# A change to a kernel

A Trainium2 kernel in raw Bass. Each change is traced through the code before it is run; then its result is given, and at the end why.

## The inputs

From the reference program:

~~~python
D_MODEL = 1024
BATCH = 1
SEQ = 512
DEPTH = 1
DEC_BATCH = 1
DEC_SEQ = 2048
PAST_LEN = 128
N_Q_HEADS = 8
N_KV_HEADS = 2
HEAD_DIM = 64
WINDOW = 128
ATTN_BLOCK = 128
GLA_HEADS = 4
GLA_HEAD_K = 64
GLA_HEAD_V = 128
GLA_GATE_RANK = 16
GLA_GATE_NORMALIZER = 16.0
GLA_CHUNK = 16
N_EXPERTS = 16
EXPERT_HIDDEN = 1024
CAPACITY_FACTOR = 2
NORM_EPS = 1e-6
ATTN_Q_WIDTH = N_Q_HEADS * HEAD_DIM
ATTN_KV_WIDTH = N_KV_HEADS * HEAD_DIM
GLA_KEY_WIDTH = GLA_HEADS * GLA_HEAD_K
GLA_VAL_WIDTH = GLA_HEADS * GLA_HEAD_V
IN_SPLITS = (ATTN_Q_WIDTH, ATTN_KV_WIDTH, ATTN_KV_WIDTH, GLA_KEY_WIDTH, GLA_KEY_WIDTH,
             GLA_VAL_WIDTH, GLA_VAL_WIDTH, GLA_GATE_RANK, GLA_GATE_RANK, D_MODEL, D_MODEL)
IN_WIDTH = (ATTN_Q_WIDTH + 2 * ATTN_KV_WIDTH + 2 * GLA_KEY_WIDTH + 2 * GLA_VAL_WIDTH
            + 2 * GLA_GATE_RANK + 2 * D_MODEL)
kernel_name = 'hybrid_swa_gla_ec_encoder'
~~~

The reference program's inputs, by name, type and shape:

~~~text
x_prompt: float32 [1, 512, 1024]
x_sample: float32 [1, 2048, 1024]
c_prompt: float32 [1, 1024]
c_sample: float32 [1, 1024]
w_ada: float32 [1, 1024, 6144]
b_ada: float32 [1, 6144]
norm_pre_mix: float32 [1, 1024]
norm_post_mix: float32 [1, 1024]
w_in: float32 [1, 1024, 4384]
attn_sink: float32 [1, 8]
gla_wa2_fwd: float32 [1, 16, 256]
gla_ba_fwd: float32 [1, 256]
gla_wa2_bwd: float32 [1, 16, 256]
gla_ba_bwd: float32 [1, 256]
gla_norm: float32 [1, 128]
w_branch_attn: float32 [1, 512, 1024]
w_branch_gla: float32 [1, 512, 1024]
w_out: float32 [1, 1024, 1024]
norm_pre_ffn: float32 [1, 1024]
norm_post_ffn: float32 [1, 1024]
w_router: float32 [1, 1024, 16]
w_gate_e: float32 [1, 16, 1024, 1024]
w_up_e: float32 [1, 16, 1024, 1024]
w_down_e: float32 [1, 16, 1024, 1024]
~~~

## The kernel

This version passes the check below. Parts that the changes do not touch are left out, as marked.

~~~python
from contextlib import ExitStack
import concourse.bass as bass
from concourse import mybir
from concourse.alu_op_type import AluOpType as ALU
ACT = mybir.ActivationFunctionType
AX = mybir.AxisListType.X
F32 = mybir.dt.float32
F32R = mybir.dt.float32r
# ... lines 9 to 14 stand in the diff
N_PROMPT, N_SAMPLE = 512, 2048
T = N_PROMPT + N_SAMPLE
BLK = 512
NB = T // BLK
TPB = BLK // P
NT = T // P
EPS = 1e-6
N_Q_HEADS, HEAD_DIM = 8, 64
ATTN_Q, ATTN_KV = 512, 128
GLA_K, GLA_V, RANK = 256, 512, 16
C_AQ, C_AK, C_AV = 0, 512, 640
C_GQ, C_GK, C_GV, C_GR = 768, 1024, 1280, 1792
C_GL, C_GA, C_GG = 2304, 2336, 3360
N_EXP, HID = 16, 1024
CAP_P, CAP_S = 2 * N_PROMPT // N_EXP, 2 * N_SAMPLE // N_EXP
CAP = CAP_P + CAP_S
WCH = 2048
def peeled(eng, n, body):
    body(0)
    if n > 2:
# ... lines 35 to 37 left out
def wait(eng, sem, value):
    if isinstance(value, int) and value <= 0:
        return
    eng.wait_ge(sem, value)
# ... lines 42 to 47 left out
class Mem:
# ... lines 49 to 54 left out
    def sb(self, name, shape, dt=F32):
        return self.stack.enter_context(self.nc.sbuf_tensor(f"{self.name}_{name}", shape, dt))
    def ps(self, name, shape, dt=F32):
        return self.stack.enter_context(self.nc.psum_tensor(f"{self.name}_{name}", shape, dt))
    def sem(self, name):
        self.sems.append(self.held.enter_context(self.nc.semaphore(f"{self.name}_{name}")))
        return self.sems[-1]
def clear_spent(pool, K):
    if K.spent is not None:
        for sem in K.spent.sems:
# ... lines 65 to 68 left out
    K.spent = M
# ... lines 70 to 74 left out
    K.ident = K.sb("ident", [P, P])
    K.a1 = K.sb("a1", [P, NB, KD])
    K.b1 = K.sb("b1", [P, NB, KD])
    K.a2 = K.sb("a2", [P, 2, KD])
    K.b2 = K.sb("b2", [P, 2, KD])
    K.cS = K.sb("cS", [P, KD, 2])
    K.neghalf = K.sb("neghalf", [P, 32])
    K.carried = K.sem("wait_carried")
    K.spent = None
    K.w_raw = K.sb("w_raw", [P, 2, WCH])
    K.h_raw = K.sb("h_raw", [P, 3, 2, BLK])
    K.h0_stored = K.sem("h0_stored")
    K.pa_w, K.gla_w = [K.sem(f"pa_w{i}") for i in range(2)], [K.sem(f"gla_w{i}") for i in range(2)]
    K.gla_h = [K.sem(f"gla_h{i}") for i in range(3)]
    K.mix_w, K.mix_a = [K.sem(f"mix_w{i}") for i in range(2)], [K.sem(f"mix_a{i}") for i in range(2)]
def load_pa_w(sp, I, K, m):
    wv = I["w_in"][0].rearrange("(k p) n -> p k n", p=P)
    name, sem = CHUNKS[m % len(CHUNKS)], K.pa_w[m % 2]
# ... lines 93 to 113 left out
def load_mix_w(sp, I, m, slot, sem):
# ... lines 115 to 119 left out
    else:
        wba = I["w_branch_attn"][0].rearrange("(h g d) n -> h d g n", h=2, d=HEAD_DIM)
        wbg = I["w_branch_gla"][0].rearrange("(k p) n -> p k n", p=P)
        cs = slice(m * P, (m + 1) * P)
        dst = slot[:, 0:KD * P].rearrange("p (k n) -> p k n", n=P)
        sp.dma_start(dst[0:HEAD_DIM, 0:4], wba[0, :, :, cs]).then_inc(sem, 16)
        sp.dma_start(dst[HEAD_DIM:P, 0:4], wba[1, :, :, cs]).then_inc(sem, 16)
        sp.dma_start(dst[:, 4:8], wbg[:, :, cs]).then_inc(sem, 32)
def load_mix_a(sp, K, S, b, i):
    o = S["oa" if i < 2 else "og"]
    src = o[2 * (i % 2):2 * (i % 2) + 2, :, b * BLK:(b + 1) * BLK].rearrange("c p n -> p c n")
    sp.dma_start(K.h_raw[:, i % 2], src).then_inc(K.mix_a[i % 2], 16)
def routing_memory(nc, K):
    K.gate1 = K.sb("gate1", [P, 2, D])
    K.logit = K.sb("logit", [P, NT, N_EXP])
    K.place = K.sb("place", [P, CAP_S], BF16)
    K.pos = K.sb("pos", [P, NT, N_EXP])
    K.vals = K.sb("vals", [P, NT, N_EXP, 5], BF16)
def phase_front(nc, K, I, S):
    CW, NCH = 256, 2 * D // 256
    with Mem(nc, "front") as M:
# ... lines 141 to 152 left out
        pa = [M.ps(f"pa{i}", [P, 2 * CW]) for i in range(NCH // 2)]
        pc = M.ps("pc", [P, 2, KD, 2])
        pt = [M.ps(f"pt{i}", [P, BLK]) for i in range(3)]
# ... lines 156 to 162 left out
        with nc.Block() as block:
            @block.sync
            def _(sp):
                wv = I["w_ada"][0].rearrange("(k p) n -> p k n", p=P)
                with nc.allow_non_contiguous_dma(reason="small vectors onto partitions"):
                    for g, c in enumerate((I["c_prompt"], I["c_sample"])):
# ... lines 169 to 175 left out
                for i in range(4):
                    sp.wait_ge(s_ha, i + 1)
                    sp.wait_ge(s_hd, i + 1)
                    src = K.h_raw[:, i] if i < 3 else h67[:]
                    sp.dma_start(S["hT"][0][:, 2 * i * BLK:2 * (i + 1) * BLK],
                                 src.rearrange("p k n -> p (k n)")).then_inc(K.h0_stored, 16)
            @block.gpsimd
            def _(pool):
# ... lines 184 to 188 left out
                pool.affine_select(out=K.ident[:], in_=K.ident[:], compare_op=ALU.not_equal, fill=1.0,
                                   base=0, pattern=[[-1, P]], channel_multiplier=1).then_inc(s_id, 1)
                pool.affine_select(out=eye[:], in_=eye[:], compare_op=ALU.not_equal, fill=1.0,
                                   base=0, pattern=[[-1, 2], [-32, 4]], channel_multiplier=1).then_inc(s_id, 1)
# ... lines 193 to 195 left out
            def _(act):
                def pair(m):
                    act.wait_ge(s_chunk, 2 * m + 2)
                    act.copy(row[:, m], pa[m][:]).then_inc(s_row, 1)
# ... lines 200 to 218 left out
            def _(pe):
# ... lines 220 to 254 left out
            def _(dve):
# ... lines 256 to 260 left out
                dve.tensor_reduce(pick[:], eye[:], AX, ALU.add).then_inc(s_eye, 1)
                dve.wait_ge(s_sq, 1)
                dve.tensor_scalar(ss[:], ss[:], 1.0 / D, EPS, ALU.mult, ALU.add).then_inc(s_ms, 1)
# ... lines 264 to 269 left out
                dve.tensor_tensor(col[:], pc[:], bT[:].unsqueeze(3).broadcast_to([P, 2, KD, 2]), ALU.add).then_inc(s_v, 1)
                dve.wait_ge(s_v, 1)
                for n in range(NB):
                    g = min(n, 1)
                    dve.scalar_tensor_tensor(out=K.a1[:, n], in0=col[:, 1, :, g], scalar=1.0, in1=norm[:],
                                             op0=ALU.add, op1=ALU.mult)
# ... lines 276 to 278 left out
                for k in range(1, KD, 2):
                    dve.wait_ge(s_t, k + 1)
                    dve.tensor_scalar(hT[k], bank[k][:], K.a1[:, 0, k:k + 1], K.b1[:, 0, k:k + 1],
                                      ALU.mult, ALU.add).then_inc(s_hd, 1)
        done(K, M)
CHUNKS = ["kv", "q01", "q23", "l", "gq", "gk", "gv0", "gv1", "gr01", "gr23"]
# ... lines 285 to 288 left out
NU = len(BLOCK_UNITS)
# ... lines 290 to 323 left out
def phase_proj_attn(nc, K, I, S):
    NH, KV, HD, W = N_Q_HEADS, 2, HEAD_DIM, 3 * P
# ... lines 326 to 328 left out
    NCH = len(CHUNKS)
# ... lines 330 to 333 left out
    with Mem(nc, "pa") as M:
# ... lines 335 to 342 left out
        vT, rank = soft[:, 0], (soft[0:2 * RANK, 1], soft[0:2 * RANK, 2])
# ... lines 344 to 364 left out
        p_t = [M.ps(f"p_t{n}", [P, BLK]) for n in range(KV)]
        p_o = M.ps("p_o", [P, BLK])
        s_c, s_z = M.sem("consts_loaded"), M.sem("wa2_zeroed")
        s_wa, s_g = M.sem("wa2_split"), M.sem("rank_low_half")
# ... lines 369 to 383 left out
        K.pa_tail = K.sem("pa_tail_stored")
# ... lines 385 to 410 left out
        with nc.Block() as block:
            @block.sync
            def _(sp):
# ... lines 414 to 459 left out
            def _(act):
# ... lines 461 to 571 left out
                for b in range(NB):
                    for j, (kind, i, c) in enumerate(BLOCK_UNITS):
# ... lines 574 to 577 left out
                        last = j == NU - 1
# ... lines 579 to 604 left out
            def _(dve):
                def split_w(m):
                    dve.wait_ge(s_whi, m + 1)
                    n = width(m)
                    low = w_hi[:, m % 2, :, n:2 * n] if CHUNKS[m % NCH] == "l" else w_lo[:, m % 2, :, 0:n]
# ... lines 610 to 726 left out
            def _(pool):
# ... lines 728 to 730 left out
                pool.affine_select(out=bias[:], in_=bias[:], compare_op=ALU.is_ge, fill=FAR, base=0,
                                   pattern=[[0, NH], [1, W]], channel_multiplier=-1).then_inc(s_tab, 1)
                pool.wait_ge(s_tab, 1)
                pool.affine_select(out=bias[:], in_=bias[:], compare_op=ALU.is_ge, fill=FAR, base=2 * P,
                                   pattern=[[0, NH], [-1, W]], channel_multiplier=1).then_inc(s_tab, 1)
# ... lines 736 to 811 left out
            def _(pe):
# ... lines 813 to 831 left out
                def scores(x):
# ... lines 833 to 836 left out
                    tok = t % TPB * P
# ... lines 838 to 887 left out
                for b in range(NB):
                    for j, (kind, i, c) in enumerate(BLOCK_UNITS):
# ... lines 890 to 914 left out
                        elif kind == "gv":
                            s = c % 2
                            tiles = range(i % 2 * 2, i % 2 * 2 + 2)
                            cs, nc_ = slice(0, 256), 256
                            for r, t in enumerate(tiles):
                                if r == len(tiles) // 2 and (b, j) in MID:
                                    step(MID[b, j])
                                ts = slice(t * P, (t + 1) * P)
# ... lines 923 to 925 left out
                        else:
                            s = c % 2
                            col = 1 if kind == "v" else i % 2
                            cs = slice(col * P, (col + 1) * P)
# ... lines 930 to 947 left out
def phase_gla(nc, K, I, S):
# ... lines 949 to 957 left out
    with Mem(nc, "gla") as M:
        L = M.sb("L", [P, 2, 4, P + 1])
        B = M.sb("B", [P, 2, 4, P + 1])
        keep = M.sb("keep", [P, 4, P + 1])
# ... lines 962 to 964 left out
        X = M.sb("X", [P, 2, 2, NLEV + 2, 2, P])
# ... lines 966 to 972 left out
        on = M.sb("on", [P, 2, 4, HV])
# ... lines 974 to 984 left out
        p_g = M.ps("p_g", [P, 2, 2, 2, P])
# ... lines 986 to 1013 left out
        K.og_tail = K.sem("og_tail_stored")
# ... lines 1015 to 1022 left out
        def nth(t, per):
# ... lines 1024 to 1059 left out
        with nc.Block() as block:
# ... lines 1061 to 1074 left out
            def _(sp):
# ... lines 1076 to 1181 left out
            def _(dve):
# ... lines 1183 to 1351 left out
            def _(act):
# ... lines 1353 to 1431 left out
            def _(pool):
# ... lines 1433 to 1489 left out
            def _(pe):
# ... lines 1491 to 1605 left out
def phase_mix(nc, K, I, S):
# ... lines 1607 to 1609 left out
    with Mem(nc, "mix") as M:
# ... lines 1611 to 1635 left out
        s_g, s_sg = [M.sem(f"gate_loaded{i}") for i in range(3)], M.sem("gate")
# ... lines 1637 to 1644 left out
        K.last_xn_stored = K.sem("last_xn_stored")
        s_row, s_add, s_gate = M.sem("rows_spread"), M.sem("gate_biased"), M.sem("gate_made")
        s_x1st, s_xnst = K.sem("x1_stored"), K.sem("xn_stored")
        K.x1_stored, K.xn_stored = s_x1st, s_xnst
# ... lines 1649 to 1688 left out
        with nc.Block() as block:
            @block.sync
            def _(sp):
# ... lines 1692 to 1706 left out
                def load_x(b, t):
# ... lines 1708 to 1711 left out
                    if b == 0:
                        sp.wait_ge(s_gate, 2)
                        src = I["x_prompt"][0][t * P:(t + 1) * P, :]
                    else:
                        at = (b - 1) * BLK + t * P
                        src = I["x_sample"][0][at:at + P, :]
# ... lines 1718 to 1730 left out
                def load_rows():
                    for g in range(2):
                        sp.dma_start(K.gate1[:, g], S["ada"][g:g + 1, 0:D].broadcast_to([P, D])).then_inc(s_row, 16)
                    sp.dma_start(x[:], I["b_ada"][:, 2 * D:3 * D].broadcast_to([P, D])).then_inc(s_row, 16)
                    sp.dma_start(K.h_raw[:, 2].rearrange("p c n -> p (c n)"),
                                 I["norm_post_mix"].broadcast_to([P, D])).then_inc(s_row, 16)
# ... lines 1737 to 1758 left out
                for t in range(TPB):
                    n = LAST * TPB + t
                    sp.wait_ge(s_xn, n + 1)
                    sp.dma_start(S["xn"][n * P:(n + 1) * P, :], xn_of(LAST, t)).then_inc(K.last_xn_stored, 16)
            @block.scalar
            def _(act):
                def split(g):
# ... lines 1766 to 1773 left out
                    act.copy(w_hi[:, g % WB, 0:n], w_raw[g % RAW][:, 0:n]).then_inc(s_whi, 1)
                def split_a(b, i):
# ... lines 1776 to 1778 left out
                    act.copy(a_hi[:, 2 * i:2 * i + 2], a_raw[:, i % 2]).then_inc(s_ahi, 1)
                def gate(g):
                    if g >= NB * KD:
                        return
                    act.wait_ge(s_g[g % 3], 16 * (g // 3 + 1))
                    act.activation(sg[:, g % 3], sg[:, g % 3], ACT.Sigmoid).then_inc(s_sg, 1)
                def evict(b, n, t):
# ... lines 1786 to 1791 left out
                    act.copy(mix[:, t, n * 512:(n + 1) * 512], bank(u)[:]).then_inc(s_ra, 1)
# ... lines 1793 to 1805 left out
                def post_b(b, t):
                    for i in range(2):
# ... lines 1808 to 1810 left out
                        act.copy(xT[:, 4 * i:4 * i + 4], p_x[i][:]).then_inc(s_te, 1)
                def keep_hi(g):
# ... lines 1813 to 1815 left out
                    act.copy(m_hi[:, g % KD], sg[:, g % 3, 0]).then_inc(s_mhi, 1)
# ... lines 1817 to 1851 left out
            def _(dve):
                def split(g):
# ... lines 1854 to 1857 left out
                    dve.tensor_tensor(w_lo[:, g % WB, 0:n], w_raw[g % RAW][:, 0:n], w_hi[:, g % WB, 0:n].bitcast(F32),
                                      ALU.subtract).then_inc(s_wlo, 1)
                def split_a(b, i):
                    dve.wait_ge(s_ahi, b * 4 + i + 1)
                    dve.tensor_tensor(a_lo[:, 2 * i:2 * i + 2], a_raw[:, i % 2], a_hi[:, 2 * i:2 * i + 2].bitcast(F32),
                                      ALU.subtract).then_inc(s_alo, 1)
                def merge(b, c):
# ... lines 1865 to 1871 left out
                    dve.tensor_tensor(sg[:, g % 3, 0], sg[:, g % 3, 0], sg[:, g % 3, 1], ALU.add).then_inc(s_mg, 1)
                def keep_lo(g):
                    dve.wait_ge(s_mhi, g + 1)
                    dve.tensor_tensor(m_lo[:, g % KD], sg[:, g % 3, 0], m_hi[:, g % KD].bitcast(F32),
                                      ALU.subtract).then_inc(s_mlo, 1)
# ... lines 1877 to 1883 left out
                def keep_logits(b, t):
# ... lines 1885 to 1887 left out
                    dve.scalar_tensor_tensor(out=K.logit[:, n], in0=K.logit[:, n], scalar=r2[:, t:t + 1], in1=rb[:, group(b)],
                                             op0=ALU.mult, op1=ALU.add).then_inc(s_le, 1)
# ... lines 1890 to 1898 left out
                def turn_bias(g):
                    wait(dve, s_r, 3 * g)
                    dve.tensor_copy(xT[:], K.b2[:, g].unsqueeze(2).broadcast_to([P, KD, P])).then_inc(s_r, 1)
# ... lines 1902 to 1908 left out
                for b in range(NB):
                    for m in range(NM):
# ... lines 1911 to 1913 left out
                        if b == 0 and m == 1:
                            dve.tensor_reduce(pick, K.ident[:].rearrange("p (j i) -> p i j", j=4)[:, 0:N_EXP], AX, ALU.add)
# ... lines 1916 to 1918 left out
                            for g in range(2):
                                dve.tensor_tensor(wra[:, g, :, 0:N_EXP], wr, K.a2[:, g].unsqueeze(2).broadcast_to([P, KD, N_EXP]),
# ... lines 1921 to 1937 left out
                        elif b < LAST:
# ... lines 1939 to 1951 left out
            def _(pool):
                def rms(ss, r, s_v, s_o, n):
                    pool.tensor_scalar(r, ss, 1.0 / D, EPS, ALU.mult, ALU.add).then_inc(s_v, 1)
# ... lines 1955 to 1973 left out
                for g in range(2):
                    pool.tensor_tensor(K.gate1[:, g], K.gate1[:, g], x[:], ALU.add).then_inc(s_add, 1)
# ... lines 1976 to 1997 left out
            def _(pe):
# ... lines 1999 to 2024 left out
                def branches(b, c):
                    s = (b * NM + c) % WB
                    for j in range(2):
                        u = b * NUB + 2 * c + j
                        read(pe, u)
                        for k in range(4 * j, 4 * j + 4):
                            if c == 0:
                                pe.wait_ge(s_alo, b * 4 + k // 2 + 1)
                            ws = slice(k * P, (k + 1) * P)
# ... lines 2034 to 2036 left out
                def out(b, n, kh):
                    s = (b * NM + 8 + 2 * n + kh) % WB
                    for t in range(TPB):
# ... lines 2040 to 2042 left out
                        ts = slice(t * P, (t + 1) * P)
                        for k in range(4 * kh, 4 * kh + 4):
                            if n == 0 and t == 0:
                                pe.wait_ge(s_mlo, b * KD + k + 1)
                            ws = slice(k % 4 * 512, k % 4 * 512 + 512)
                            mm = product3(pe, bank(u)[:], m_hi[:, k, ts], m_lo[:, k, ts], w_hi[:, s, ws], w_lo[:, s, ws],
# ... lines 2049 to 2055 left out
                        pe.wait_ge(s_wlo, b * NM + m + 1)
                        if b and m in (2, 4, 6, 8):
                            turn_x1(b - 1, m // 2 - 1)
                        if b and m in (3, 5, 7, 9):
                            logits(b - 1, (m - 3) // 2)
                        if b and m in (4, 6, 8, 10):
                            logit_sum(b - 1, m // 2 - 2)
                        if b == 0 and m in (3, 6):
                            router_bias(m // 3 - 1)
                        if m < 8:
                            branches(b, m)
                        else:
                            out(b, (m - 8) // 2, m % 2)
                for t in range(TPB):
                    turn_x1(LAST, t)
                    if t:
                        logit_sum(LAST, t - 1)
                    logits(LAST, t)
                logit_sum(LAST, TPB - 1)
        done(K, M)
# ... lines 2076 to 2109 stand in the diff
                sp.wait_ge(s_z, 1)
                for n in range(NT // NZ):
                    sp.dma_start(S["y"][n * NZ * P:(n + 1) * NZ * P, :].rearrange("(t p) d -> p t d", p=P),
                                 zero[:].rearrange("p (t d) -> p t d", t=NZ)).then_inc(s_zst, 16)
                sp.wait_ge(s_zst, 16 * (NT // NZ))
# ... lines 2115 to 2165 stand in the diff
                def link(ins):
# ... lines 2167 to 2241 stand in the diff
    K.x1 = K.sb("x1", [P, N_KEPT, D])
    K.s_x1 = K.sem("x1_kept")
    K.h2 = K.sb("h2", [P, KD, CAP])
    K.x_hi, K.x_lo = K.sb("x_hi", [P, KD, CAP], F32R), K.sb("x_lo", [P, KD, CAP], F32R)
    K.sample_added, K.prompt_added = K.sem("sample_added"), K.sem("prompt_added")
def kept_x1(K, t):
    if t < N_KEPT:
        return K.x1[:, t]
    if t < N_KEPT + 3:
        return K.h_raw[:, t - N_KEPT].rearrange("p c n -> p (c n)")
    i = t - N_KEPT - 3
    flat = (K.h2[:], K.x_hi[:].bitcast(F32), K.x_lo[:].bitcast(F32))[i // 2].rearrange("p k n -> p (k n)")
    return flat[:, i % 2 * D:(i % 2 + 1) * D]
def phase_experts(nc, K, I, S, outs):
    NM, NF = 12, HID // P
    ROWS = [P, P, CAP_P]
    AT = [0, P, 2 * P]
    with Mem(nc, "moe") as M:
        w_raw = K.w_raw
        w_hi, w_lo = M.sb("w_hi", [P, 2, WCH], F32R), M.sb("w_lo", [P, 2, WCH], F32R)
# ... lines 2262 to 2264 left out
        h_hi, h_lo = M.sb("h_hi", [P, NF, CAP + CAP_P], F32R), M.sb("h_lo", [P, NF, CAP_S], F32R)
        ys = M.sb("ys", [P, 3, D])
        yp = M.sb("yp", [CAP_P, 512])
        oh = M.sb("oh", [P, NT, CAP_S], BF16)
# ... lines 2269 to 2273 left out
        pg = [M.ps(f"pg{i}", [P, 512]) for i in range(4)]
        pd = [M.ps(f"pd{i}", [P, 512]) for i in range(3)]
        pr = M.ps("pr", [P, 3, 5])
        s_w, s_whi, s_wlo = [M.sem(f"w_loaded{i}") for i in range(2)], M.sem("w_hi"), M.sem("w_lo")
        s_oh, s_ls, s_lc, s_ix = M.sem("one_hot"), M.sem("list_sums"), M.sem("list_step"), M.sem("list_made")
        s_ic, s_g, s_t = M.sem("idx_copied"), M.sem("gathered"), M.sem("rows_turned")
# ... lines 2280 to 2293 left out
        def tile_of(buffers, i):
            flat = buffers[i // 4].rearrange("p a n -> p (a n)")
            return flat[:, i % 4 * D:(i % 4 + 1) * D]
# ... lines 2297 to 2305 left out
        def chunk_done(eng, e, m):
            if m < 8:
                wait(eng, s_u, e * 16 + 2 * m + 2)
            elif m % 2 == 0:
# ... lines 2310 to 2314 left out
        with nc.Block() as block:
            @block.sync
            def _(sp):
# ... lines 2318 to 2322 left out
                def body(e):
                    for m in range(NM):
                        wait(sp, s_wlo, e * NM + m - 1)
                        if m < 8:
                            src = (gate, up)[m % 2][e, :, :, m // 2 * 256:m // 2 * 256 + 256]
                            dst = w_raw[:, m % 2].rearrange("p (k n) -> p k n", n=256)
                        else:
                            h, g = (m - 8) // 2, m % 2
                            src = down[e, :, 4 * g:4 * g + 4, h * 512:h * 512 + 512]
                            dst = w_raw[:, m % 2].rearrange("p (k n) -> p k n", n=512)
                        sp.dma_start(dst, src).then_inc(s_w[m % 2], 16)
# ... lines 2334 to 2349 left out
                    if is_exp(e, 0):
                        for g in range(2):
                            sp.dma_start(K.gate1[:, g], S["ada"][g:g + 1, 3 * D:4 * D].broadcast_to([P, D])).then_inc(s_rows, 16)
                        sp.dma_start(K.x1[:, 0], I["b_ada"][:, 5 * D:6 * D].broadcast_to([P, D])).then_inc(s_rows, 16)
                        sp.dma_start(K.x1[:, 1], I["norm_post_ffn"].broadcast_to([P, D])).then_inc(s_rows, 16)
# ... lines 2355 to 2357 left out
                for n, t in enumerate(ORDER):
# ... lines 2359 to 2363 left out
            def _(pool):
                def gather(e):
# ... lines 2366 to 2375 left out
                    for r in range(3):
                        held(pool, K)
                        pool.indirect_dma_start(out=xs[0:ROWS[r], r], out_offset=None, in_=S["xn"],
                                                in_offset=bass.IndirectOffsetOnAxis(ap=ig[0:ROWS[r], r:r + 1], axis=0))\
                            .then_inc(s_g, 16)
                def scatter(e):
# ... lines 2382 to 2385 left out
                    for r in range(3):
                        pool.wait_ge(s_de, e * 6 + 3 + r + 1)
                        held(pool, K)
                        pool.indirect_dma_start(out=S["y"], out_offset=bass.IndirectOffsetOnAxis(ap=isc[0:ROWS[r], r:r + 1], axis=0),
                                                in_=ys[0:ROWS[r], r], in_offset=None, compute_op=ALU.add)\
                            .then_inc(s_sc if not is_exp(e, N_EXP - 1) else (K.sample_added if r < 2 else K.prompt_added), 16)
                pool.memset(xs[CAP_P:P, 2], 0.0).then_inc(s_rest, 1)
                pool.wait_ge(s_rest, 1)
                def body(e):
                    if is_exp(e, 0):
                        pool.wait_ge(K.xn_stored, 16 * TPB * (NB - 1))
                        pool.wait_ge(K.last_xn_stored, 16 * TPB)
# ... lines 2398 to 2402 left out
                    if is_exp(e, 0):
                        pool.wait_ge(s_rows, 64)
                        for g in range(2):
                            pool.tensor_tensor(K.gate1[:, g], K.gate1[:, g], K.x1[:, 0], ALU.add).then_inc(s_gadd, 1)
# ... lines 2407 to 2410 left out
                for i, (a, z) in enumerate(BATCHES):
                    pool.wait_ge(s_q, z)
                    pool.tensor_scalar(rs_fin[:, a:z], ss[:, a:z], 1.0 / D, EPS, ALU.mult, ALU.add).then_inc(s_v, 1)
# ... lines 2414 to 2416 left out
            def _(act):
                def split(e, m):
# ... lines 2419 to 2423 left out
                    act.copy(w_hi[:, m % 2], w_raw[:, m % 2]).then_inc(s_whi, 1)
                def x_split(e):
                    chunk_done(act, e - 1, 7)
                    for k in range(KD):
                        act.wait_ge(s_h2, e * KD + k + 1)
                        act.copy(x_hi[:, k], h2[:, k]).then_inc(s_xhi, 1)
                def body(e):
# ... lines 2431 to 2435 left out
                    act.copy(g_now[:], gv[:]).then_inc(s_gn, 1)
                    for m in range(NM):
                        if m + 1 < NM:
                            split(e, m + 1)
                        elif not is_exp(e, N_EXP - 1):
                            split(e + 1, 0)
                        if m < 8:
                            for i in range(2):
# ... lines 2444 to 2448 left out
                                else:
                                    act.wait_ge(s_hd, f + 1)
                                    wait(act, s_d, e * 6)
                                    act.copy(h_hi[:, m // 2 * 2 + i, 0:CAP], hd[:, i]).then_inc(s_hhi, 1)
                        elif m % 2 == 1:
                            for r in range(3):
# ... lines 2455 to 2458 left out
                                if r == 2:
                                    act.copy(yp[:], pd[2][CAP_P:2 * CAP_P, :]).then_inc(s_yl, 1)
                                    act.wait_ge(s_yp, e * 2 + h + 1)
                                src = yp[:] if r == 2 else pd[r][:]
                                act.activation(ys[0:ROWS[r], r, h * 512:(h + 1) * 512], src, ACT.Copy,
# ... lines 2464 to 2484 left out
            def _(dve):
                def split(e, m):
                    dve.wait_ge(s_whi, e * NM + m + 1)
                    dve.tensor_tensor(w_lo[:, m % 2], w_raw[:, m % 2], w_hi[:, m % 2].bitcast(F32),
                                      ALU.subtract).then_inc(s_wlo, 1)
                def one_hot(e, tiles):
                    wait(dve, s_ls, e)
                    for t in tiles:
                        n = CAP_P if t < N_PROMPT // P else CAP_S
                        ins = dve.tensor_scalar(oh[:, t, 0:n], K.place[:, 0:n],
                                                K.pos[:, t, bass.ds(e, 1)], None, ALU.is_equal)
                    ins.then_inc(s_oh, 1)
                def make_list(e):
                    dve.wait_ge(s_ls, e + 1)
                    dve.tensor_copy(lst[:, 0:2], pr[:, 0:2])
                    dve.tensor_copy(lst[0:CAP_P, 2], pr[0:CAP_P, 2]).then_inc(s_lc, 1)
                    dve.wait_ge(s_lc, 2 * e + 2)
                    dve.tensor_tensor(lf[:, :, 0], lst[:, :, 0], lst[:, :, 1], ALU.add)
                    dve.tensor_tensor(lf[:, :, 1], lst[:, :, 2], lst[:, :, 3], ALU.add).then_inc(s_lc, 1)
# ... lines 2504 to 2507 left out
                    dve.tensor_tensor(gv[:], lf[:, :, 1], lst[:, :, 4], ALU.add).then_inc(s_ix, 1)
                def rows(e, k):
                    dve.wait_ge(s_t, e * KD + k + 1)
                    wait(dve, s_xlo, e * KD - KD + k + 1)
                    dve.tensor_scalar(h2[:, k, 0:CAP_S], pg[k % 4][:, 0:CAP_S], K.a2[:, 1, k:k + 1], K.b2[:, 1, k:k + 1],
                                      ALU.mult, ALU.add)
                    dve.tensor_scalar(h2[:, k, CAP_S:CAP], pg[k % 4][:, CAP_S:CAP], K.a2[:, 0, k:k + 1], K.b2[:, 0, k:k + 1],
                                      ALU.mult, ALU.add).then_inc(s_h2, 1)
                def x_split(e):
                    for k in range(KD):
                        dve.wait_ge(s_xhi, e * KD + k + 1)
                        dve.tensor_tensor(x_lo[:, k], h2[:, k], x_hi[:, k].bitcast(F32), ALU.subtract).then_inc(s_xlo, 1)
                dve.memset(lst[:], 0.0).then_inc(s_lc, 1)
                dve.wait_ge(s_lc, 1)
                def body(e):
# ... lines 2523 to 2531 left out
                    for m in range(NM):
# ... lines 2533 to 2536 left out
                        if m < 8 and m % 2 == 1:
# ... lines 2538 to 2545 left out
                            for i in range(2):
# ... lines 2547 to 2550 left out
                                dve.tensor_tensor(h_hi[:, n, CAP:CAP + CAP_P], hd[:, i, CAP_S:CAP],
                                                  h_hi[:, n, CAP_S:CAP].bitcast(F32), ALU.subtract).then_inc(s_hlo, 1)
# ... lines 2553 to 2562 left out
                        if m in (9, 11):
                            n = e * 2 + (m - 9) // 2
                            dve.wait_ge(s_yl, n + 1)
                            dve.tensor_tensor(yp[:], yp[:], pd[2][0:CAP_P, :], ALU.add).then_inc(s_yp, 1)
# ... lines 2567 to 2569 left out
                for n, t in enumerate(ORDER):
                    dve.wait_ge(s_r, [i for i, (a, z) in enumerate(BATCHES) if a <= n < z][0] + 1)
# ... lines 2572 to 2575 left out
                    dve.tensor_tensor(o_tile(n), o_tile(n), kept_x1(K, t), ALU.add).then_inc(s_o, 1)
            @block.tensor
            def _(pe):
# ... lines 2579 to 2600 left out
                def body(e):
# ... lines 2602 to 2605 left out
                    for m in range(NM):
# ... lines 2607 to 2623 left out
                        else:
                            h, g = (m - 8) // 2, m % 2
                            for r in range(3):
# ... lines 2627 to 2629 left out
                                for k in range(4):
# ... lines 2631 to 2634 left out
                                    if r == 2:
                                        both = h_hi[:, f, CAP_S:CAP + CAP_P]
# ... lines 2637 to 2649 left out
def encoder_layer(nc, *args):
    I = dict(zip(_INS, args))
# ... lines 2652 to 2654 left out
    S = {name: scratch(name, shape) for name, shape in (
        ("hT", [NB, P, KD * BLK]), ("ada", [2, 4 * D]),
        ("gq", [2, P, T]), ("gk", [2, P, T]), ("gv", [T, 4 * P]), ("gr", [4, P, T]),
        ("la", [4, P, T]), ("oa", [4, P, T]), ("og", [4, P, T]),
        ("gate", [2 * KD, P, T]),
        ("x1", [T, D]), ("xn", [T, D]), ("y", [T, D]))}
# ... lines 2661 to 2691 left out
~~~

## The check

Each version is built for the chip and then run in the instruction-level simulator with its race detector on. The run must end, and the outputs must be finite and agree with the reference within bounds. A version can fail by a data race, a semaphore race, a deadlock, NaN or inf, wrong values, a read of memory that it has not written, or a refusal by the build. The simulator fills memory that was never written with NaN and refuses most reads of bytes that still belong to an earlier tile. The race detector takes semaphore waits and drains, with what follows from them, as order. Queue order serves between TensorE's matmuls and transposes, except in the row-tile case below; on another engine it does not order a compute instruction's write after an earlier compute instruction's read, whatever the distance. It also counts as data races, when nothing orders them, two engines on one PSUM bank and 32-partition quadrant, reads included; two matmuls from different row tiles of one tiling mode into one bank and quadrant; and two Pool instructions in which different Q7 cores both read or both write the same 16 partitions, the cores being counted from each operand's start partition. A wait on an engine's compute instruction covers its earlier compute instructions. Most reads of SBUF or PSUM bytes last written under another tensor's name are refused, padding included.

## Change 1, to the kernel above

~~~diff
--- before.py
+++ after.py
@@ -9,6 +9,7 @@
 BF16 = mybir.dt.bfloat16
 I32 = mybir.dt.int32
 U32 = mybir.dt.uint32
+U16 = mybir.dt.uint16
 P = 128
 D = 1024
 KD = D // P
@@ -2076,34 +2077,45 @@
 def phase_route(nc, K, I, S):
     GE = 2 * N_EXP
     PT = N_PROMPT // P
-    STEPS = 15
+    HI_ROUNDS, LO_ROUNDS = 8, 7
+    STEPS = HI_ROUNDS + LO_ROUNDS
+    LO_BITS = 2 * LO_ROUNDS
     PARTS = ((PT, 10), (10, 16), (16, NT), (0, PT))
     NZ = 4
+    NP1, NPAD = PT + 1, NT + 2
     with Mem(nc, "route") as M:
         aff = M.sb("aff", [P, NT, N_EXP])
         mx, sm = M.sb("mx", [P, NT]), M.sb("sm", [P, NT])
-        thr = M.sb("thr", [P, 2, N_EXP], I32)
-        cand, bits = M.sb("cand", [P, 2, 3, N_EXP], I32), M.sb("bits", [P, 2, 3, N_EXP], I32)
-        keep = M.sb("keep", [P, 2, 3, N_EXP], I32)
+        whole = M.sb("whole", [P, NT, N_EXP], I32)
+        key_hi, key_lo = M.sb("key_hi", [P, NT, N_EXP], U16), M.sb("key_lo", [P, NT, N_EXP], U16)
+        low, over = M.sb("low", [P, NT, N_EXP]), M.sb("over", [P, NT, N_EXP])
+        cand = M.sb("cand", [P, 3, GE], U16)
+        thr, base, kept, gain = M.sb("thr", [P, GE]), M.sb("base", [P, 3, GE]), M.sb("kept", [P, 3, GE]), M.sb("gain", [P, GE])
+        nth = M.sb("nth", [P, 3, GE])
+        thr16 = M.sb("thr16", [P, GE], U16)
         ge3 = M.sb("ge3", [P, NT, 3, N_EXP], BF16)
         cap = M.sb("cap", [P, GE])
         need = M.sb("need", [P, GE])
-        ge = M.sb("ge", [P, NT, N_EXP], BF16)
-        eq = M.sb("eq", [P, NT, N_EXP], BF16)
+        eq, gt = M.sb("eq", [P, N_EXP, NPAD], BF16), M.sb("gt", [P, N_EXP, NPAD], BF16)
+        eq_run, gt_run = M.sb("eq_run", [P, N_EXP, NPAD], BF16), M.sb("gt_run", [P, N_EXP, NPAD], BF16)
+        fits = M.sb("fits", [P, N_EXP, NPAD], BF16)
         ones, tri = M.sb("ones", [P, P], BF16), M.sb("tri", [P, P], BF16)
-        tot, seg, run = (M.sb(n, [P, N_EXP, NT]) for n in ("tot", "seg", "run"))
-        rank, sel = M.sb("rank", [P, NT, N_EXP]), M.sb("sel", [P, NT, N_EXP])
-        part, rest = M.sb("part", [P, NT, N_EXP]), M.sb("rest", [P, NT, N_EXP])
+        fours = M.sb("fours", [P, P], BF16)
+        seg = M.sb("seg", [P, N_EXP, NPAD])
+        tied, rank = M.sb("tied", [P, N_EXP, NPAD]), M.sb("rank", [P, N_EXP, NPAD])
+        part = M.sb("part", [P, 2, NT, N_EXP])
         tok = M.sb("tok", [P, 2, NT])
         zero = M.sb("zero", [P, NZ * D])
-        p_c, p_3 = M.ps("p_c", [P, GE]), M.ps("p_3", [P, 2, 3, N_EXP])
-        p_w, p_t = M.ps("p_w", [P, NT, N_EXP]), M.ps("p_t", [P, NT, N_EXP])
+        p_3 = M.ps("p_3", [P, 3, GE])
+        p_e, p_g = M.ps("p_e", [P, N_EXP, NPAD]), M.ps("p_g", [P, N_EXP, NPAD])
         s_v, s_g, s_e, s_o = M.sem("vector_step"), M.sem("consts"), M.sem("exp_done"), M.sem("order")
         s_x, s_z, s_zst = M.sem("shifted"), M.sem("zeroed"), M.sem("y_zeroed")
         s_ge, s_cnt = M.sem("compared"), M.sem("counted")
-        def both(f):
-            f(slice(0, PT), slice(0, N_EXP), PT)
-            return f(slice(PT, NT), slice(N_EXP, GE), NT - PT)
+        s_aff, s_vh, s_vr = M.sem("affinity"), M.sem("value_part"), M.sem("value_rest")
+        s_eq, s_gt, s_eqr, s_gtr = M.sem("equal"), M.sem("greater"), M.sem("equal_run"), M.sem("greater_run")
+        s_er, s_gr = M.sem("equal_ranked"), M.sem("greater_ranked")
+        GROUPS = ((slice(PT, NT), slice(NP1, NPAD - 1), slice(N_EXP, GE), NT - PT),
+                  (slice(0, PT), slice(0, PT), slice(0, N_EXP), PT))
         with nc.Block() as block:
             @block.sync
             def _(sp):
@@ -2115,51 +2127,66 @@
             @block.gpsimd
             def _(pool):
                 pool.memset(ones[:], 1.0)
+                pool.memset(fours[:], float(CAP_S // CAP_P))
                 pool.memset(tri[:], 1.0)
+                pool.memset(eq[:], 0.0)
+                pool.memset(gt[:], 0.0)
+                pool.memset(fits[:], 0.0)
+                pool.memset(tied[:], 0.0)
                 pool.memset(cap[:, 0:N_EXP], float(CAP_P))
                 pool.memset(cap[:, N_EXP:GE], float(CAP_S))
+                for i in range(3):
+                    pool.memset(nth[:, i], float(i + 1))
                 pool.memset(seg[:], 1.0).then_inc(s_o, 1)
                 pool.wait_ge(s_o, 1)
                 pool.memset(seg[:, :, 0:1], 0.0)
-                pool.memset(seg[:, :, PT:PT + 1], 0.0)
+                pool.memset(seg[:, :, NP1:NP1 + 1], 0.0)
                 pool.affine_select(out=tri[:], in_=tri[:], compare_op=ALU.is_gt, fill=0.0, base=0,
                                    pattern=[[1, P]], channel_multiplier=-1)
-                pool.iota(K.place[:], pattern=[[1, CAP_S]], base=0, channel_multiplier=0,
+                pool.iota(K.place[:], pattern=[[1, CAP_S]], base=1, channel_multiplier=0,
                           allow_small_or_imprecise_dtypes=True)
                 for n in range(2):
                     ins = pool.iota(tok[:, n], pattern=[[(P, 0)[n], NT]], base=0, channel_multiplier=n,
                                     allow_small_or_imprecise_dtypes=True)
                 ins.then_inc(s_g, 1)
+                pool.wait_ge(K.last_xn_stored, 16 * TPB)
                 pool.memset(zero[:], 0.0).then_inc(s_z, 1)
                 clear_spent(pool, K)
+                for n in range(2):
+                    pool.wait_ge(s_vh, n + 1)
+                    if n:
+                        pool.wait_ge(s_vr, n)
+                    pool.tensor_tensor(part[:, n], (aff[:], part[:, 0])[n], K.vals[:, :, :, 2 + n], ALU.subtract).then_inc(s_vr, 1)
             @block.scalar
             def _(act):
                 act.wait_ge(s_x, 1)
                 act.activation(aff[:], aff[:], ACT.Exp).then_inc(s_e, 1)
+                act.wait_ge(s_g, 1)
+                for n in range(2):
+                    act.copy(K.vals[:, :, :, n], tok[:, n].unsqueeze(2).broadcast_to([P, NT, N_EXP]))
+                act.wait_ge(s_aff, 1)
+                for n in range(3):
+                    wait(act, s_vr, n)
+                    act.copy(K.vals[:, :, :, 2 + n], aff[:] if n == 0 else part[:, n - 1]).then_inc(s_vh, 1)
             @block.tensor
             def _(pe):
                 pe.wait_ge(s_g, 1)
-                def count(src):
-                    for t in range(NT):
-                        g = 0 if t < PT else 1
-                        ins = pe.matmul(p_c[:, g * N_EXP:(g + 1) * N_EXP], ones[:], src[:, t],
-                                        start=t in (0, PT), stop=t in (PT - 1, NT - 1))
-                    ins.then_inc(s_cnt, 1)
                 for n in range(STEPS):
                     for i, (a, z) in enumerate(PARTS):
                         pe.wait_ge(s_ge, len(PARTS) * n + i + 1)
                         for t in range(a, z):
-                            ins = pe.matmul(p_3[:, 0 if t < PT else 1].rearrange("p i e -> p (i e)"), ones[:],
-                                            ge3[:, t].rearrange("p i e -> p (i e)"),
+                            g = 0 if t < PT else 1
+                            ins = pe.matmul(p_3[:, :, g * N_EXP:(g + 1) * N_EXP], (fours, ones)[g][:], ge3[:, t],
                                             start=t in (0, PT), stop=t in (PT - 1, NT - 1))
                     ins.then_inc(s_cnt, 1)
-                pe.wait_ge(s_ge, len(PARTS) * STEPS + 1)
-                count(ge)
-                for n, src in enumerate((eq, ge)):
-                    pe.wait_ge(s_ge, len(PARTS) * STEPS + 1 + n)
-                    flat = src[:].rearrange("p t e -> p (t e)")
-                    pe.matmul(p_w[:].rearrange("p t e -> p (t e)"), tri[:], flat, start=True, stop=True)
-                    pe.matmul(p_t[:].rearrange("p t e -> p (t e)"), ones[:], flat, start=True, stop=True).then_inc(s_cnt, 1)
+                def before(out, flags, s_flags, runs, s_runs):
+                    pe.wait_ge(s_flags, 1)
+                    pe.matmul(out[:], tri[:], flags[:], start=True, stop=False)
+                    pe.wait_ge(s_runs, 1)
+                    pe.matmul(out[:, :, NP1 + 1:NPAD], ones[:], runs[:, :, NP1:NPAD - 1], start=False, stop=False)
+                    return pe.matmul(out[:, :, 1:NP1], ones[:], runs[:, :, 0:PT], start=False, stop=True)
+                before(p_e, eq, s_eq, eq_run, s_eqr).then_inc(s_er, 1)
+                before(p_g, gt, s_gt, gt_run, s_gtr).then_inc(s_gr, 1)
             @block.vector
             def _(dve):
                 step = [0]
@@ -2167,75 +2194,89 @@
                     step[0] += 1
                     ins.then_inc(s_v, 1)
                     dve.wait_ge(s_v, step[0])
+                def spread(x):
+                    return x[:].unsqueeze(1).broadcast_to([P, 3, GE])
+                def size(n):
+                    return float(4 ** (HI_ROUNDS - 1 - n if n < HI_ROUNDS else STEPS - 1 - n))
                 link(dve.tensor_reduce(mx[:], K.logit[:], AX, ALU.max))
                 dve.tensor_tensor(aff[:], K.logit[:], mx[:].unsqueeze(2).broadcast_to([P, NT, N_EXP]),
                                   ALU.subtract).then_inc(s_x, 1)
+                dve.wait_ge(s_g, 1)
+                dve.memset(thr[:], 0.0)
+                dve.tensor_scalar(cand[:], nth[:], size(0), None, ALU.mult)
                 dve.wait_ge(s_e, 1)
                 link(dve.tensor_reduce(sm[:], aff[:], AX, ALU.add))
                 link(dve.reciprocal(sm[:], sm[:]))
-                link(dve.tensor_tensor(aff[:], aff[:], sm[:].unsqueeze(2).broadcast_to([P, NT, N_EXP]), ALU.mult))
-                dve.wait_ge(s_g, 1)
-                link(dve.memset(thr[:], 0))
-                for i in range(3):
-                    dve.memset(bits[:, :, i], (i + 1) << (2 * STEPS - 2))
-                    link(dve.memset(cand[:, :, i], (i + 1) << (2 * STEPS - 2)))
-                def compare(out, other, op):
-                    def f(ts, cs, n):
-                        g = cs.start // N_EXP
-                        return dve.tensor_tensor(out[:, ts], aff[:, ts], other[:, g].bitcast(F32).unsqueeze(1)
-                                                 .broadcast_to([P, n, N_EXP]), op)
-                    return both(f)
-                def compare3():
+                dve.tensor_tensor(aff[:], aff[:], sm[:].unsqueeze(2).broadcast_to([P, NT, N_EXP]), ALU.mult).then_inc(s_aff, 1)
+                dve.wait_ge(s_aff, 1)
+                link(dve.tensor_scalar(whole[:], aff[:].bitcast(I32), LO_BITS, None, ALU.logical_shift_right))
+                link(dve.tensor_copy(key_hi[:], whole[:]))
+                def compare3(key):
                     for a, z in PARTS:
-                        g = 0 if a < PT else 1
-                        dve.tensor_tensor(ge3[:, a:z], aff[:, a:z].unsqueeze(2).broadcast_to([P, z - a, 3, N_EXP]),
-                                          cand[:, g].bitcast(F32).unsqueeze(1).broadcast_to([P, z - a, 3, N_EXP]),
+                        c = slice(0, N_EXP) if a < PT else slice(N_EXP, GE)
+                        dve.tensor_tensor(ge3[:, a:z], key[:, a:z].unsqueeze(2).broadcast_to([P, z - a, 3, N_EXP]),
+                                          cand[:, :, c].unsqueeze(1).broadcast_to([P, z - a, 3, N_EXP]),
                                           ALU.is_ge).then_inc(s_ge, 1)
-                def both_groups(x):
-                    return x[:].rearrange("p (g e) -> p g e", g=2).unsqueeze(2).broadcast_to([P, 2, 3, N_EXP])
-                def place_in_token(n):
-                    link(dve.tensor_copy(K.vals[:, :, :, n], tok[:, n].unsqueeze(2).broadcast_to([P, NT, N_EXP])))
-                def high_part(n, src):
-                    link(dve.tensor_copy(K.vals[:, :, :, 2 + n], src[:]))
-                def rest_of(n, src):
-                    link(dve.tensor_copy(part[:], K.vals[:, :, :, 2 + n]))
-                    link(dve.tensor_tensor(rest[:], src[:], part[:], ALU.subtract))
                 for n in range(STEPS):
-                    compare3()
-                    link(dve.tensor_scalar(bits[:], bits[:], 2, None, ALU.logical_shift_right))
-                    if n < 2:
-                        place_in_token(n)
-                    elif n in (2, 4, 6):
-                        high_part(n // 2 - 1, aff if n == 2 else rest)
-                    elif n in (3, 5):
-                        rest_of(n // 2 - 1, aff if n == 3 else rest)
+                    compare3(key_hi if n < HI_ROUNDS else key_lo)
+                    if n not in (0, HI_ROUNDS):
+                        link(dve.tensor_tensor(thr[:], thr[:], gain[:], ALU.add))
+                    if n == 0:
+                        link(dve.tensor_scalar(whole[:], aff[:].bitcast(I32), (1 << LO_BITS) - 1, None, ALU.bitwise_and))
+                    elif n == 1:
+                        link(dve.tensor_scalar(low[:], whole[:], 1.0, None, ALU.add))
+                    last = n in (HI_ROUNDS - 1, STEPS - 1)
+                    if not last:
+                        link(dve.scalar_tensor_tensor(out=base[:], in0=nth[:], scalar=size(n + 1), in1=spread(thr),
+                                                      op0=ALU.mult, op1=ALU.add))
                     dve.wait_ge(s_cnt, n + 1)
-                    link(dve.tensor_tensor(keep[:], p_3[:], both_groups(cap), ALU.is_ge))
-                    for i in range(3):
-                        link(dve.copy_predicated(thr[:], keep[:, :, i], cand[:, :, i]))
-                    link(dve.tensor_tensor(cand[:], thr[:].unsqueeze(2).broadcast_to([P, 2, 3, N_EXP]), bits[:], ALU.bitwise_or))
-                compare(ge, thr, ALU.is_gt)
-                compare(eq, thr, ALU.is_equal).then_inc(s_ge, 1)
-                dve.wait_ge(s_cnt, STEPS + 1)
-                link(dve.tensor_tensor(need[:], cap[:], p_c[:], ALU.subtract))
-                def ranks(n):
-                    dve.wait_ge(s_cnt, STEPS + 2 + n)
-                    link(dve.tensor_copy(tot[:], p_t[:].rearrange("p t e -> p e t")))
-                    link(dve.tensor_tensor_scan(run[:].rearrange("p e t -> p (e t)"), seg[:].rearrange("p e t -> p (e t)"),
-                                                tot[:].rearrange("p e t -> p (e t)"), 0.0, ALU.mult, ALU.add))
-                    link(dve.tensor_tensor(run[:], run[:], tot[:], ALU.subtract))
-                    link(dve.tensor_tensor(rank[:], p_w[:], run[:].rearrange("p e t -> p t e"), ALU.add))
-                ranks(0)
-                def within(ts, cs, n):
-                    return dve.tensor_tensor(sel[:, ts], rank[:, ts], need[:, cs].unsqueeze(1).broadcast_to([P, n, N_EXP]),
-                                             ALU.is_lt)
-                link(both(within))
-                link(dve.tensor_tensor(sel[:], sel[:], eq[:], ALU.mult))
-                link(dve.tensor_tensor(sel[:], sel[:], ge[:], ALU.add))
-                dve.tensor_copy(ge[:], sel[:]).then_inc(s_ge, 1)
-                ranks(1)
-                link(dve.scalar_tensor_tensor(out=rank[:], in0=rank[:], scalar=1.0, in1=sel[:], op0=ALU.add, op1=ALU.mult))
-                link(dve.tensor_scalar(K.pos[:], rank[:], -1.0, None, ALU.add))
+                    link(dve.tensor_scalar(kept[:], p_3[:], float(CAP_S), size(n), ALU.is_ge, ALU.mult))
+                    link(dve.tensor_reduce(gain[:], kept[:].rearrange("p i c -> p c i"), AX, ALU.add))
+                    if not last:
+                        link(dve.tensor_tensor(cand[:], base[:], spread(gain), ALU.add))
+                    elif n == HI_ROUNDS - 1:
+                        link(dve.tensor_tensor(thr[:], thr[:], gain[:], ALU.add))
+                        for ts, _, cs, m in GROUPS:
+                            ins = dve.tensor_tensor(over[:, ts], key_hi[:, ts], thr[:, cs].unsqueeze(1).broadcast_to([P, m, N_EXP]),
+                                                    ALU.subtract)
+                        link(ins)
+                        link(dve.scalar_tensor_tensor(out=over[:], in0=over[:], scalar=float(1 << LO_BITS), in1=low[:],
+                                                      op0=ALU.mult, op1=ALU.add))
+                        dve.memset(thr[:], 1.0)
+                        dve.tensor_scalar(cand[:], nth[:], size(n + 1), 1.0, ALU.mult, ALU.add)
+                        link(dve.tensor_scalar(key_lo[:], over[:], 0.0, float((1 << LO_BITS) + 1), ALU.max, ALU.min))
+                link(dve.tensor_tensor(thr16[:], thr[:], gain[:], ALU.add))
+                def flags(out, op, sem):
+                    for ts, ps, cs, m in GROUPS:
+                        ins = dve.tensor_tensor(out[:, :, ps].rearrange("p e t -> p t e"), key_lo[:, ts],
+                                                thr16[:, cs].unsqueeze(1).broadcast_to([P, m, N_EXP]), op)
+                    ins.then_inc(sem, 1)
+                def running(out, src, sem):
+                    dve.tensor_tensor_scan(out[:].rearrange("p e t -> p (e t)"), seg[:].rearrange("p e t -> p (e t)"),
+                                           src[:].rearrange("p e t -> p (e t)"), 0.0, ALU.mult, ALU.add).then_inc(sem, 1)
+                flags(eq, ALU.is_equal, s_eq)
+                flags(gt, ALU.is_gt, s_gt)
+                dve.wait_ge(s_eq, 1)
+                running(eq_run, eq, s_eqr)
+                dve.wait_ge(s_gt, 1)
+                running(gt_run, gt, s_gtr)
+                dve.wait_ge(s_er, 1)
+                dve.wait_ge(s_gr, 1)
+                dve.tensor_tensor(need[:, 0:N_EXP], cap[:, 0:N_EXP], p_g[:, :, PT], ALU.subtract)
+                link(dve.tensor_tensor(need[:, N_EXP:GE], cap[:, N_EXP:GE], p_g[:, :, NPAD - 1], ALU.subtract))
+                def against_need(out, op):
+                    for _, ps, cs, m in GROUPS:
+                        ins = dve.tensor_tensor(out[:, :, ps], p_e[:, :, ps],
+                                                need[:, cs].unsqueeze(2).broadcast_to([P, N_EXP, m]), op)
+                    return ins
+                against_need(fits, ALU.is_lt)
+                link(against_need(tied, ALU.min))
+                dve.scalar_tensor_tensor(out=rank[:], in0=p_g[:], scalar=1.0, in1=tied[:], op0=ALU.add, op1=ALU.add)
+                link(dve.tensor_tensor(fits[:], fits[:], eq[:], ALU.mult))
+                link(dve.tensor_tensor(fits[:], fits[:], gt[:], ALU.add))
+                for ts, ps, _, m in GROUPS:
+                    ins = dve.tensor_tensor(K.pos[:, ts].rearrange("p t e -> p e t"), rank[:, :, ps], fits[:, :, ps], ALU.mult)
+                link(ins)
         done(K, M)
 N_KEPT = 12
 def final_memory(nc, K):
~~~

### Trace

1. The diff, hunk by hunk.
- Adds dtype `U16`.
- `phase_route` setup: rounds split 8 + 7, `LO_BITS` = 14, `NP1` = 5, `NPAD` = 22. New SBUF tensors (`whole`, keys, `low`, `over`, u16 `cand`, padded `eq`/`gt`/runs, `fits`, `fours`, two-slot `part`). PSUM becomes `p_3`, `p_e`, `p_g`. New semaphores s_aff, s_vh, s_vr, s_eq, s_gt, s_eqr, s_gtr, s_er, s_gr.
- Pool: more memsets, `K.place` from base 1, a wait on `K.last_xn_stored` before `zero`, and two subtractions.
- ScalarE: fills `K.vals`.
- TensorE: strided `p_3` output; `before` replaces `p_w`/`p_t`/`p_c`.
- VectorE: a 16-bit two-level search, then flags, scans and ranks.

2. Constants. Pool memsets `eq`, `gt`, `fits`, `tied`, `nth`, `fours`; the last one, of `seg`, raises s_o. `pool.wait_ge(s_o, 1)` precedes the zeroing of seg columns 0 and 5 and the rewrite of `tri`. s_g rises on the last iota, and a wait covers Pool's earlier instructions. VectorE waits s_g before reading `nth`, TensorE before `ones`/`fours`/`tri`, ScalarE before `tok`. Can VectorE overwrite `eq` before Pool's memset lands? No: its `dve.wait_ge(s_g, 1)` precedes all such writes.

3. The `zero` memset and memory left by the mix phase. Its last xn stores may still be reading SBUF under route's tensors. Route's old footprint, added up per partition, is 15,808 B before `zero` and 32,192 B with it. The new one is 21,632 B before `zero` and 38,016 B with it. Mix's layout is left out. The old version wrote bytes 0 to 32,192 with no printed wait and passed, so every non-`zero` tensor now lies inside a range already shown free. Only `zero` goes past it, and `pool.wait_ge(K.last_xn_stored, 16 * TPB)` stands in front of it. The value is 64: four stores of 16 on that semaphore, already issued. No deadlock; the experts' later wait for 64 still holds.

4. High search. The affinity is at most 1.0 = 0x3F800000, so `whole`, the affinity's bits >> 14, is at most 65,024 and fits u16; integers below 2^24 survive the fp32 path. n = 0: cand = 16384, 32768, 49152. `compare3` raises s_ge four times; TensorE accumulates tiles 4..9, 10..15, 16..19, then 0..3, and raises s_cnt to 1. Prompt counts use `fours`, so 4·count ≥ 256 means count ≥ 64. `kept` is flag × size, `gain` the sum of three monotone flags, and cand = base + gain with base = thr + nth·size(1). n = 1: thr takes gain 0 before the new base. A middle trip, n = 4: thr holds gains 0 to 3, base adds size(5) = 16. n = 7: size 1; thr += gain 6, then gain 7. The result is the greatest threshold with enough entries. The largest candidate is 65,535.

5. Hazards inside the loop. Is `cand` rewritten under an earlier compare's read? The rewrite follows `dve.wait_ge(s_cnt, n + 1)`; TensorE raised that after waiting all four compares, so the reads are done. `ge3` is rewritten after the same wait, hence after TensorE's reads. `p_3` is read in a linked instruction before the next compare, so TensorE's next write follows it. `gain`, `thr`, `base` and `kept` are linked at each use. `whole` is rewritten at n = 0, after the linked copy to `key_hi`.

6. PSUM flags on `p_3`. The group at t = 4 starts with a clear; the one at t = 0 clears the whole bank's bits again. The Trainium skill's PSUM page says `first_mm` clears bits, not data, over the bank and written quadrants. The sample sums are finished by then, their columns are disjoint, and no later matmul of the round adds to them. The strided [P, 3, 16] output sets bits only on its own columns.

7. Switch to the low half. over = key_hi − thr; then over·16384 + low with low = lo + 1 in 1..16384. Equal high key gives lo + 1 exactly. One below gives at most 0, clamped to 0. One above gives at least 16,385, clamped to 16,385. Does fp32 rounding at large `over` matter? Only far past the clamp, so no. The thr memset to 1.0 follows the linked reads of thr; cand becomes 4097, 8193, 12289; the link on `key_lo` covers both unlinked writes. n = 8 skips the thr addition, as `n not in (0, HI_ROUNDS)` says. n = 14 has size 1; then thr16 = thr + gain, at most 16,384.

8. `K.vals`. ScalarE writes slots 0 and 1 from `tok` (128·t up to 2432 and 0..127, exact in bf16). After s_aff it writes slot 2, s_vh = 1. Pool: part0 = aff − slot 2, s_vr = 1. ScalarE waits 1, writes slot 3, s_vh = 2. Pool waits s_vh 2 and s_vr 1, makes part1, s_vr = 2. ScalarE waits 2 and writes slot 4. Every read is ordered and the cycle ends. Pool operands are all SBUF. Each of these semaphores has one incrementing engine. The last s_vh increment has no waiter in this block; its consumer is the next block, and the printed lines show no earlier reader.

9. Prefix counts. `flags` fills columns 5..20 for sample and 0..3 for prompt; 4 and 21 keep Pool's zeros. The scan restarts at columns 0 and 5 through `seg`; runs reach at most 16, exact in bf16. `before` puts tri·flags over all 22 columns with start, then adds ones·runs[5:21] into 6..21 and runs[0:4] into 1..4. tri holds p < i, giving an exclusive rank. Column 4 becomes the prompt total and 21 the sample total, which is what `need` reads. TensorE waits s_eq/s_gt and s_eqr/s_gtr; VectorE waits its own s_eq and s_gt before scanning.

10. Does the sharing of banks hurt? A tensor is 1408 B. The old four tensors summed to 3072 B and packed bare would have crossed a 2 KiB bank, so bare packing is ruled out. Even with `p_3` and `p_e` in one bank, VectorE's last `p_3` read is linked before the flags that release `p_e`. VectorE reads `p_e`/`p_g` only after both s_er and s_gr, when TensorE has finished. Each of those VectorE instructions has one PSUM tensor input. The early columns receive no `stop=True` of their own; the PSUM page says `last_mm` has no observable effect on hardware, and that hardware allows a synchronised read of a partial sum.

11. Final positions. fits = (E < need)·eq + gt; rank = G + 1 + min(E, need). A greater entry gets one plus the kept entries before it, and so does a kept tie. `tied` is linked before rank; rank is covered by the next link. pos = rank·fits is 0 for an unselected entry and 1..256 otherwise, matching `place` 1..256, all exact in bf16; prompt uses 1..64. The old minus one and base 0 are replaced together.

12. Builder limits. The one new form with no precedent in the printed code is a bf16 output of `tensor_tensor_scan`; the Trainium skill does not say it is refused. Integer ops act on I32 with immediates, and compares use u16 converted exactly.

13. Weighing: no fault was found. The riskiest new access is `zero` reaching 38,016 B over mix's pending stores, closed by `pool.wait_ge(K.last_xn_stored, 16 * TPB)`. What remains is a builder objection to the bf16 scan or the hidden layout. The forecast is a pass.

Verdict before the run: it passes the check (chance of passing: 82 in 100).

### Result

The version passed the check. It also gave the right result on a Trainium2 chip.

## Why change 1 passed

A near version failed with a data race:

~~~text
RaceCondition: Single-core race (core 0)
WRITE(route_zero) without proper synchronization with prior op READ(mix_w_third) that updates c_last_xn_stored to 64, but this WRITE only waited on c_last_xn_stored >= 0 since its last clear or decrement (20 increments before that are not counted). The prior op is SDMA packets on HWDGE queue of SP (qSPDynamicHW) engines 0,1,2,3,4,5,6,7,8,9,10,11,12,13,14,15 (#623 on engine 0).
[cut]
~~~

From that version to this one:

~~~diff
--- before.py
+++ after.py
@@ -2150,4 +2150,5 @@
                                     allow_small_or_imprecise_dtypes=True)
                 ins.then_inc(s_g, 1)
+                pool.wait_ge(K.last_xn_stored, 16 * TPB)
                 pool.memset(zero[:], 0.0).then_inc(s_z, 1)
                 clear_spent(pool, K)
~~~

The place most easily broken is `zero`. By the printed shapes, the tensors in front of it grow from 15,808 to 21,632 bytes per partition, so its end moves from 32,192 to 38,016. Mix's last stores, `sp.dma_start(S["xn"][n * P:(n + 1) * P, :], xn_of(LAST, t)).then_inc(K.last_xn_stored, 16)`, may still be reading SBUF when route starts.

The near version lacks only `pool.wait_ge(K.last_xn_stored, 16 * TPB)`. Its message names `WRITE(route_zero)` against `READ(mix_w_third)` by SP's DMA, which brings the semaphore to 64, while the write had waited only for 0. In this version Pool waits for 16 × 4 = 64 and then issues `pool.memset(zero[:], 0.0).then_inc(s_z, 1)`.

The rule is in the DMA skill page and the message: the full completion count shows that a DMA has finished with its buffer. The old kernel had no such wait on that memset and passed; its smaller footprint likely stopped short of the bytes being read.

The search holds because `cand` and `ge3` are rewritten only after `dve.wait_ge(s_cnt, n + 1)`. The positions agree because `base=1` in `K.place` goes with the rank's added 1.0.

The trace in hindsight. The forecast was right, and step 3 decided it: its totals 15,808, 32,192, 21,632 and 38,016 recount correctly, and the near run confirms that `zero` needs the wait for 64.

Step 4, "The largest candidate is 65,535", is false: that is only an upper bound. With keys of at most 65,024 no kept threshold passes 65,024, so the largest candidate is at most 65,280 (64,512 + 3·256 at n = 3). It fits u16 either way.

Step 10, "The early columns receive no `stop=True` of their own", is false: columns 1 to 4 get `start=False, stop=True`; columns 0 and 5 to 21 lack it. The order is unaffected.

Step 12, "The one new form with no precedent", is false: the diff also adds `U16` with VectorE operands in it, besides the bf16 scan.

Steps 3 and 10 leaned on unprinted layouts, mix's SBUF and the PSUM packing. The result settles the build's acceptance of the bf16 scan, the u16 keys and the strided `p_3` and prefix outputs.

To carry over. When a change grows the tensors laid out over an earlier phase's SBUF, add up the new extent and check that the first write past the old one waits for the full completion count of DMAs still reading there.
